# A change to a kernel

A Trainium2 kernel in raw Bass. Each change is traced through the code before it is run; then its result is given, and at the end why.

## The inputs

From the reference program:

~~~python
D_MODEL = 1024
BATCH = 1
SEQ = 512
DEPTH = 2
N_A_LAYERS = DEPTH // 2
N_B_LAYERS = DEPTH - N_A_LAYERS
CONV_WIDTH = 2 * D_MODEL
CONV_KERNEL = 31
N_HEADS = 16
QK_NOPE_DIM = 128
QK_ROPE_DIM = 64
V_HEAD_DIM = 128
KV_LORA_RANK = D_MODEL // 4
Q_LORA_RANK = D_MODEL // 2
ROPE_THETA = 10000.0
Q_BLOCK = 128
LN_EPS = 1e-5
RMS_EPS = 1e-6
MASK_VALUE = -1e30
kernel_name = "yoco_conformer_conv_mla_deepnorm"
_drawn_inputs = setup_inputs
def setup_inputs(seed: int = 0) -> dict:
    key = jax.random.key(seed)
    ks = jax.random.split(key, 20)
    f32 = jnp.float32
    beta = (8.0 * DEPTH) ** -0.25
    E = CONV_WIDTH
    HV = N_HEADS * V_HEAD_DIM
    def dense(k, shape, fan_in, scale=1.0):
        return jax.random.normal(k, shape, f32) * (scale * fan_in ** -0.5)
    def gain(k, shape):
        return 1.0 + 0.02 * jax.random.normal(k, shape, f32)
    def small(k, shape):
        return 0.02 * jax.random.normal(k, shape, f32)
    return {
        "x": jax.random.normal(ks[0], (BATCH, SEQ, D_MODEL), f32),
        "positions": jnp.broadcast_to(jnp.arange(SEQ, dtype=jnp.int32), (BATCH, SEQ)),
        "ln_g": gain(ks[1], (DEPTH, D_MODEL)),
        "ln_b": small(ks[2], (DEPTH, D_MODEL)),
        "a_w_in": dense(ks[3], (N_A_LAYERS, D_MODEL, 3 * E), D_MODEL),
        "a_b_in": small(ks[4], (N_A_LAYERS, 3 * E)),
        "a_conv_w": dense(ks[5], (N_A_LAYERS, CONV_KERNEL, E), CONV_KERNEL),
        "a_conv_b": small(ks[6], (N_A_LAYERS, E)),
        "a_norm_g": gain(ks[7], (N_A_LAYERS, E)),
        "a_norm_b": small(ks[8], (N_A_LAYERS, E)),
        "a_w_out": dense(ks[9], (N_A_LAYERS, E, D_MODEL), E, beta),
        "a_b_out": small(ks[10], (N_A_LAYERS, D_MODEL)),
        "kv_w_down": dense(ks[11], (D_MODEL, KV_LORA_RANK + QK_ROPE_DIM), D_MODEL),
        "kv_norm_g": gain(ks[12], (KV_LORA_RANK,)),
        "kv_w_uk": dense(ks[13], (KV_LORA_RANK, N_HEADS, QK_NOPE_DIM), KV_LORA_RANK),
        "kv_w_uv": dense(ks[14], (KV_LORA_RANK, N_HEADS, V_HEAD_DIM), KV_LORA_RANK),
        "b_w_in": dense(ks[15], (N_B_LAYERS, D_MODEL, Q_LORA_RANK + HV), D_MODEL),
        "b_q_norm_g": gain(ks[16], (N_B_LAYERS, Q_LORA_RANK)),
        "b_w_uq": dense(ks[17], (N_B_LAYERS, Q_LORA_RANK, N_HEADS, QK_NOPE_DIM + QK_ROPE_DIM), Q_LORA_RANK),
        "b_w_out": dense(ks[18], (N_B_LAYERS, HV, D_MODEL), HV, beta),
    }
def setup_inputs(seed=0):
    import zlib
    import numpy as np
    out = dict(_drawn_inputs(seed))
    spreads = {}
    factors = {'a_b_in': 8.0,
     'a_conv_b': 8.0,
     'a_norm_g': 8.0,
     'a_norm_b': 8.0,
     'a_b_out': 4.085,
     'kv_norm_g': 8.0,
     'b_q_norm_g': 8.0}
    for name, (base, spread) in spreads.items():
        noise = np.random.default_rng([zlib.crc32(name.encode()), seed]).standard_normal(out[name].shape)
        drawn = base * np.exp(spread * noise) if base else spread * noise
        out[name] = __import__('jax').numpy.asarray(drawn.astype(out[name].dtype))
    for name, factor in factors.items():
        out[name] = (out[name] * factor).astype(out[name].dtype)
    return out
~~~

## The kernel

This version passes the check below. Parts that the changes do not touch are left out, as marked.

~~~python
from contextlib import ExitStack
import numpy as np
import concourse.bass as bass
from concourse import mybir
F32 = mybir.dt.float32
F32R = mybir.dt.float32r
I32 = mybir.dt.int32
ALU = mybir.AluOpType
ACT = mybir.ActivationFunctionType
P = 128
BANK = 512
DEPTH = 2
D_MODEL = 1024
SEQ = 512
CONV_WIDTH = 2 * D_MODEL
TAPS = 31
PAD = TAPS - 1
N_HEADS = 16
NOPE = 128
ROPE = 64
# ... lines 21 to 28 left out
SM_SCALE = float((NOPE + ROPE) ** -0.5)
# ... lines 30 to 35 left out
PAIRS = N_HEADS // 2
# ... lines 37 to 52 left out
UK = QR + KQ * 2 * ROPE
# ... lines 54 to 69 left out
def wait(eng, semaphore, value):
    if not isinstance(value, int) or value > 0:
        eng.wait_ge(semaphore, value)
def trunk_kernel(nc, x, positions, ln_g, ln_b, a_w_in, a_b_in, a_conv_w, a_conv_b, a_norm_g,
# ... lines 74 to 85 left out
    with ExitStack() as ctx:
        def sem(name):
            return ctx.enter_context(nc.semaphore(name))
# ... lines 89 to 94 left out
        def at(name, base, offset_words, shape, dtype=F32):
            return nc.alloc_sbuf_tensor_at(name, shape, dtype, offset=base + 4 * offset_words)
# ... lines 97 to 101 left out
        TILE = SEQ
        reg_x = region(8 * TILE)
        reg_xt = region(16 * TILE)
        reg_u = region(CT * (SEQ + PAD))
# ... lines 106 to 108 left out
        reg_e = region(4 * TILE)
# ... lines 110 to 144 left out
        u = at("u", reg_u, 0, [P, CT, SEQ + PAD])
# ... lines 146 to 156 left out
        g_hi = at("g_hi", reg_u, 0, [P, CT, SEQ], F32R)
        g_lo = at("g_lo", reg_z, 0, [P, CT, SEQ], F32R)
        csum = at("csum", reg_e, 0, [P, SEQ])
        vsum = at("vsum", reg_e, TILE, [P, SEQ])
        vsum_odd = at("vsum_odd", reg_e, 2 * TILE, [P, SEQ])
        tap_product = [at(f"tap_product{i}", reg_e, (2 + i) * TILE, [P, SEQ]) for i in range(2)]
# ... lines 163 to 174 left out
        b_newton = at("b_newton", reg_xt, 15 * TILE, [P, SEQ])
        b_rstd = at("b_rstd", reg_e, 0, [P, 2, SEQ])
        cq_hi = at("cq_hi", reg_u, 0, [P, KQ, SEQ], F32R)
        cq_lo = at("cq_lo", reg_u, 4 * TILE, [P, KQ, SEQ], F32R)
        ckv_hi = at("ckv_hi", reg_u, 8 * TILE, [P, KV, SEQ], F32R)
        ckv_lo = at("ckv_lo", reg_u, 10 * TILE, [P, KV, SEQ], F32R)
        kr_hi = at("kr_hi", reg_u, 12 * TILE, [P, SEQ], F32R)
        kr_lo = at("kr_lo", reg_u, 13 * TILE, [P, SEQ], F32R)
        qr_raw = at("qr_raw", reg_u, 14 * TILE, [P, SEQ])
        qr_swap = at("qr_swap", reg_u, 15 * TILE, [P, SEQ])
        gate = at("gate", reg_z, 0, [P, N_HEADS, SEQ])
        k_hi = [at(f"k_hi{i}", reg_acc, (0 + i) * TILE, [P, SEQ], F32R) for i in range(2)]
        k_lo = [at(f"k_lo{i}", reg_acc, (2 + i) * TILE, [P, SEQ], F32R) for i in range(2)]
        q_hi = [at(f"q_hi{i}", reg_acc, (4 + i) * TILE, [P, SEQ], F32R) for i in range(2)]
# ... lines 189 to 196 stand in the diff
            return [at(f"{name}{slot}_{n}", base, offset, [P, hi - lo], F32R)
                    for n, ((base, offset), (lo, hi)) in enumerate(zip(places, BUNDLE_PARTS))]
        FIRST = 2
        bundle_hi = [bundle_tiles("bundle_hi", i, [(reg_w, i * BUNDLE), (reg_w, i * BUNDLE + UK)])
                     for i in range(2)]
        bundle_lo = [bundle_tiles("bundle_lo", i, [(reg_w, (2 + i) * BUNDLE), (reg_w, (2 + i) * BUNDLE + UK)])
                     for i in range(2)]
        bundle_hi.append(bundle_tiles("bundle_hi", FIRST, [(reg_x, 2 * (BUNDLE - UK)), (reg_x, 0)]))
        bundle_lo.append(bundle_tiles("bundle_lo", FIRST, [(reg_xt, 8 * TILE + BUNDLE), (reg_x, BUNDLE - UK)]))
        def piece(parts, lo, hi):
            n = 0 if hi <= UK else 1
            return parts[n][:, lo - BUNDLE_PARTS[n][0]:hi - BUNDLE_PARTS[n][0]]
        score_order = (3, 2, 1, 0)
        turn_groups = ((3, ((3, 0),), 1), (1, ((1, 0),), 3), (2, ((2, 0), (0, 3 * P)), 4))
# ... lines 211 to 213 left out
        fg_hi = [at(f"fg_hi{i}", reg_u, i * TILE, [P, SEQ], F32R) for i in range(4)]
        fg_lo = [at(f"fg_lo{i}", reg_u, (4 + i) * TILE, [P, SEQ], F32R) for i in range(4)]
        bank = [ctx.enter_context(nc.psum_tensor(f"bank{i}", [P, BANK], F32)) for i in range(8)]
        x_landed = [sem(f"x_landed{r}") for r in range(RT)]
        small_landed = sem("small_landed")
        w_landed = [sem(f"w_landed{i}") for i in range(RAW_SLOTS)]
        w_hi_ready, w_lo_ready, w_used = sem("w_hi_ready"), sem("w_lo_ready"), sem("w_used")
        ident_ready, consts_ready = sem("ident_ready"), sem("consts_ready")
        vec_turned, taps_turned, vec_ready = sem("vec_turned"), sem("taps_turned"), sem("vec_ready")
        taps_hi_ready, taps_lo_ready, taps_ready = sem("taps_hi_ready"), sem("taps_lo_ready"), sem("taps_ready")
        x_turned, xt_hi_ready, xt_lo_ready = sem("x_turned"), sem("xt_hi_ready"), sem("xt_lo_ready")
        table_step, angles_ready, rope_ready = sem("table_step"), sem("angles_ready"), sem("rope_ready")
        evacuated = sem("evacuated")
        u_ready, pad_ready = sem("u_ready"), sem("pad_ready")
        diag_hi_ready, diag_lo_ready = sem("diag_hi_ready"), sem("diag_lo_ready")
        cu_hi_ready, cu_lo_ready = sem("cu_hi_ready"), sem("cu_lo_ready")
        pe_conv_done, pe_conv_kept = sem("pe_conv_done"), sem("pe_conv_kept")
        product_ready, product_added = sem("product_ready"), sem("product_added")
        tap_done, csum_done, sums_cleared = sem("tap_done"), sem("csum_done"), sem("sums_cleared")
        mean_done, centered, squared, vsum_done, vsum_odd_done, var_done = (
            sem("mean_done"), sem("centered"), sem("squared"), sem("vsum_done"), sem("vsum_odd_done"),
            sem("var_done"))
        var_ready, rstd_cols_ready, rstd_diag_ready, rstd_spread, rstd_ready, stat_step = (
            sem("var_ready"), sem("rstd_cols_ready"), sem("rstd_diag_ready"), sem("rstd_spread"), sem("rstd_ready"),
            sem("stat_step"))
        scaled, silu_done, gated, g_hi_ready, g_lo_ready = (
            sem("scaled"), sem("silu_done"), sem("gated"), sem("g_hi_ready"), sem("g_lo_ready"))
        res_landed, res_scaled, res_ready = sem("res_landed"), sem("res_scaled"), sem("res_ready")
        y_done, y_step, var_row_ready, rstd_row_ready, rstd_step, row_ready = (
            sem("y_done"), sem("y_step"), sem("var_row_ready"), sem("rstd_row_ready"),
            sem("rstd_step"), sem("row_ready"))
        h_turned, ht_copied, ht_hi_ready, ht_lo_ready, ht_lo_pool = (
            sem("h_turned"), sem("ht_copied"), sem("ht_hi_ready"), sem("ht_lo_ready"), sem("ht_lo_pool"))
        b_step, b_sum_done, b_var_ready, b_std_ready, b_rstd_ready = (
            sem("b_step"), sem("b_sum_done"), sem("b_var_ready"),
            sem("b_std_ready"), sem("b_rstd_ready"))
        lat_scaled, lat_hi_ready, lat_lo_ready = sem("lat_scaled"), sem("lat_hi_ready"), sem("lat_lo_ready")
        k_swapped = sem("k_swapped")
# ... lines 252 to 259 stand in the diff
        prob_turned, pt_hi_ready, pt_lo_ready, pv_done, gate_ready = (
            sem("prob_turned"), sem("pt_hi_ready"), sem("pt_lo_ready"), sem("pv_done"), sem("gate_ready"))
        ln_rows_landed = sem("ln_rows_landed")
        stored = sem("stored")
        SMALL_DMAS = 9
        SHARED_TILE = 2
        SHARES = (1, 1, 3, 5)
        assert sum(SHARES) * (ROUNDS - 1) == TAPS - 1 and sum(SHARES) % 2 == 0
        MEAN_AT, VAR_AT = 11, 14
        PROJ_BANK = (7, 5, 6, 7, 5, 5, 6)
        SQUARE_STEPS = (2 * KV - 1, 2 * KV - 1 + 2 * KQ - 1)
        def landed_value(c):
            extra = 16 if isinstance(c, int) and c >= ROPE_CHUNK and (c - ROPE_CHUNK) % RAW_SLOTS == 0 else 0
            return 16 * (c // RAW_SLOTS + 1) + extra
# ... lines 274 to 276 left out
        def heads_loop(eng, step):
            with eng.Fori(0, ROUNDS - 1) as g:
# ... lines 279 to 284 left out
        def _(sp):
            def raw_free(c):
                wait(sp, w_hi_ready, c - RAW_SLOTS + 1)
                wait(sp, w_lo_ready, c - RAW_SLOTS + 1)
            def load_columns(c, slot, source, column, n=P):
                sp.dma_start(w_raw[slot][:].rearrange("p (k m) -> p k m", m=P),
# ... lines 291 to 296 left out
            for r in range(RT):
                sp.dma_start(x_in[:, r, :], x_rows[:, r, :]).then_inc(x_landed[r], 16)
# ... lines 299 to 301 left out
            sp.dma_start(taps_raw[:], a_conv_w[0]).then_inc(small_landed, 16)
            for row, vector, n in ((V_BIN, a_b_in, 3 * CT), (V_CONVB, a_conv_b, CT),
                                   (V_NG, a_norm_g, CT), (V_NB, a_norm_b, CT), (V_QG, b_q_norm_g, KQ)):
                sp.dma_start(vec_raw[row:row + n, :], vector.rearrange("a (n p) -> (a n) p", p=P)
                             ).then_inc(small_landed, 16)
            sp.dma_start(vec_raw[V_KVG:V_KVG + KV, :], kv_norm_g.rearrange("(n p) -> n p", p=P)
                         ).then_inc(small_landed, 16)
            sp.dma_start(freq[:], rope_freq).then_inc(small_landed, 16)
            sp.dma_start(pos_int[:], positions.broadcast_to([P, SEQ])).then_inc(small_landed, 16)
            load_value_gate(0, 1)
            with sp.Fori(1, ROUNDS) as j:
                load_value_gate(j)
            with sp.Fori(0, ROUNDS) as j:
# ... lines 315 to 317 left out
            def load_output_a(k):
                raw_free(OUT0 + k)
                sp.dma_start(w_raw[k % 2][:], w_out_a[k]).then_inc(w_landed[k % 2], 16)
            for k in range(SLOTS):
                load_output_a(k)
            sp.wait_ge(w_used, OUT0)
            sp.dma_start(res[:], x_rows).then_inc(res_landed, 16)
            sp.dma_start(ln_rows[:, 0, :], ln_g[0:1, :].broadcast_to([P, D_MODEL])).then_inc(res_landed, 16)
            sp.dma_start(ln_rows[:, 1, :], ln_b[0:1, :].broadcast_to([P, D_MODEL])).then_inc(res_landed, 16)
            sp.dma_start(ln_rows[:, 2, :], a_b_out.broadcast_to([P, D_MODEL])).then_inc(res_landed, 16)
            for k in range(SLOTS, CT):
                load_output_a(k)
            for n in range(LATENTS):
# ... lines 331 to 334 left out
                elif n == KV:
                    halves = w_raw[c % 2][:].rearrange("p (k b m) -> p b k m", b=2, m=ROPE)
                    for b in range(2):
                        sp.dma_start(halves[:, b], w_down[:, :, KV_RANK:KV_RANK + ROPE]
# ... lines 339 to 344 left out
            sp.wait_ge(evacuated, OUT0 + KV + 1)
            for b in range(4):
                sp.dma_start(k_swap[32 * b:32 * b + 32, :], lat[32 * (b ^ 1):32 * (b ^ 1) + 32, KV, :]
                             ).then_inc(k_swapped, 16)
            with sp.Fori(1, ROUNDS - 1) as j:
                for s in range(ROUND):
                    raw_free(BZ0 + ROUND * j + s)
                    load_columns(None, (BZ0 + s) % 2, w_in_b, Q_RANK + (ROUND * j + s) * P)
            def load_bundle(p):
                wait(sp, bundle_hi_ready, 2 * p)
                wait(sp, bundle_lo_ready, 2 * p)
                for off, source in ((UK, w_uk), (UV, w_uv)):
                    sp.dma_start(bundle_raw[:, off:off + KV * 2 * NOPE].rearrange("p (k m) -> p k m", k=KV),
                                 source[:, :, bass.ds(p * 2 * NOPE, 2 * NOPE)]).then_inc(bundle_landed, 16)
                for e in range(2):
                    qn = bundle_raw[:, QN:BUNDLE].rearrange("p (k e m) -> p e k m", k=KQ, e=2)
                    qr = bundle_raw[:, QR:UK].rearrange("p (k e m) -> p e k m", k=KQ, e=2)
                    sp.dma_start(qn[:, e], w_uq[:, :, bass.ds(2 * p + e, 1), 0:NOPE].rearrange("p k o m -> p k (o m)")
                                 ).then_inc(bundle_landed, 16)
                    sp.dma_start(qr[:, e], w_uq[:, :, bass.ds(2 * p + e, 1), NOPE:NOPE + ROPE].rearrange("p k o m -> p k (o m)")
                                 ).then_inc(bundle_landed, 16)
            def swap_rotary(p):
                sp.wait_ge(qr_kept, p + 1)
                for b in range(4):
                    sp.dma_start(qr_swap[32 * b:32 * b + 32, :], qr_raw[32 * (b ^ 1):32 * (b ^ 1) + 32, :]
                                 ).then_inc(q_swapped, 16)
            for i in range(N_HEADS - ROUND, N_HEADS):
                if i == N_HEADS - 2:
                    sp.wait_ge(lat_scaled, LATENTS)
# ... lines 374 to 385 stand in the diff
                raw_free(c)
                sp.dma_start(w_raw[c % 2][:], w_out_b[k]).then_inc(w_landed[c % 2], 16)
                if k == 1:
                    sp.wait_ge(pv_done, N_HEADS)
                    sp.dma_start(ln_rows_b[:, 0, :], ln_g[1:2, :].broadcast_to([P, D_MODEL])
                                 ).then_inc(ln_rows_landed, 16)
                    sp.dma_start(ln_rows_b[:, 1, :], ln_b[1:2, :].broadcast_to([P, D_MODEL])
                                 ).then_inc(ln_rows_landed, 16)
            for r in range(RT):
                for half in range(HALVES):
                    cols = slice(half * BANK, (half + 1) * BANK)
                    sp.wait_ge(row_ready, HALVES * (RT + r) + half + 1)
                    sp.dma_start(out_rows[:, r, cols], res[:, r, cols]).then_inc(stored, 16)
            sp.wait_ge(stored, 16 * RT * HALVES)
        @block.gpsimd
        def _(pool):
# ... lines 402 to 413 left out
            def split_lo(c, raw, slot):
                pool.wait_ge(w_hi_ready, c + 1)
                wait(pool, w_used, c - SLOTS + 1)
                nc.gpsimd.tensor_tensor(w_lo[slot][:], w_raw[raw][:], w_hi[slot][:].bitcast(F32),
                                        ALU.subtract).then_inc(w_lo_ready, 1)
# ... lines 419 to 450 left out
            def conv_input_lo(j):
                pool.wait_ge(cu_hi_ready, j)
                nc.gpsimd.tensor_tensor(cu_lo[:], u[:, bass.ds(ROUND * j - 1, 1), :].rearrange("p o n -> p (o n)"),
                                        cu_hi[:].bitcast(F32), ALU.subtract).then_inc(cu_lo_ready, 1)
# ... lines 455 to 459 left out
            with pool.Fori(1, ROUNDS) as j:
# ... lines 461 to 493 left out
            def turned_lo(q):
                r, half = q // 2, q % 2
                cut = (slice(None), slice(4 * half, 4 * half + 4), slice(r * P, (r + 1) * P))
                pool.wait_ge(ht_hi_ready, q + 1)
                pool.wait_ge(ht_copied, q + 1)
                nc.gpsimd.tensor_tensor(ht_lo[cut], ht_copy[:, q, :].rearrange("p (k n) -> p k n", k=4),
                                        ht_hi[cut].bitcast(F32), ALU.subtract).then_inc(ht_lo_pool, 1)
            def split_bundle_lo(p, slot, part):
                lo, hi = BUNDLE_PARTS[part]
                pool.wait_ge(bundle_hi_ready, 2 * p + part + 1)
                nc.gpsimd.tensor_tensor(bundle_lo[slot][part][:], bundle_raw[:, lo:hi],
                                        bundle_hi[slot][part][:].bitcast(F32), ALU.subtract
                                        ).then_inc(bundle_lo_ready, 1)
            rstd_of_row(0, 0)
            rstd_of_row(1, 1)
            turned_lo(0)
            rstd_of_row(2, 2)
            turned_lo(1)
            turned_lo(2)
            turned_lo(3)
            split_lo(LAT0, LAT0 % 2, LAT0 % SLOTS)
            rstd_of_row(3, 3)
            for c in range(LAT0 + 1, FIN0):
                split_lo(c, c % 2, c % SLOTS)
# ... lines 518 to 541 stand in the diff
                split_lo(c, c % 2, c % SLOTS)
            for r in range(RT):
                rstd_of_row(RT + r, r)
        @block.scalar
        def _(act):
            def split_hi(c, raw, slot, landed):
                act.wait_ge(w_landed[raw], landed)
                wait(act, w_used, c - SLOTS + 1)
                nc.scalar.activation(w_hi[slot][:], w_raw[raw][:], ACT.Copy).then_inc(w_hi_ready, 1)
            def keep_value_gate(t, s):
                wait(act, u_ready, t - 1)
                act.wait_ge(w_used, 2 * t + 1)
                nc.scalar.activation(val[s % 2][:], bank[2 * s % 4][:], ACT.Identity,
                                     bias=vec[:, bass.ds(V_BIN + t, 1)]).then_inc(evacuated, 1)
# ... lines 556 to 575 left out
            def tap_times_u(k, slot):
                bias = {"bias": vec[:, V_CONVB + SHARED_TILE:V_CONVB + SHARED_TILE + 1]} if isinstance(k, int) and k == 0 else {}
                wait(act, product_added, k)
                nc.scalar.activation(tap_product[slot][:], u[:, SHARED_TILE, bass.ds(k, SEQ)],
                                     ACT.Identity if bias else ACT.Copy,
                                     scale=conv_w[:, bass.ds(k + SHARED_TILE * TAPS, 1)], **bias).then_inc(product_ready, 1)
            def conv_matrices(j, part):
                if part == 0:
                    act.wait_ge(w_used, 2 * ROUND * j - 1)
                for k in range(*((0, TAPS // 2) if part == 0 else (TAPS // 2, TAPS))):
                    nc.scalar.activation(
                        diag_lo[:, k, :], ident[:], ACT.Copy,
                        scale=conv_w_lo[:, bass.ds(j * (ROUND * TAPS) - TAPS + k, 1)].bitcast(F32)
                    ).then_inc(diag_lo_ready, 1)
            def conv_input_hi(j):
                act.wait_ge(u_ready, ROUND * j)
                nc.scalar.activation(cu_hi[:], u[:, bass.ds(ROUND * j - 1, 1), :].rearrange("p o n -> p (o n)"),
                                     ACT.Copy).then_inc(cu_hi_ready, 1)
# ... lines 594 to 598 left out
            for q in range(2 * RT):
                r, half = q // 2, q % 2
                act.wait_ge(x_turned, q + 1)
                nc.scalar.activation(xt_hi[:, 4 * half:4 * half + 4, r * P:(r + 1) * P],
                                     bank[q % 4][:].rearrange("p (k n) -> p k n", k=4), ACT.Copy
# ... lines 604 to 607 left out
            nc.scalar.activation(conv_w_hi[:], bank[4][:, 0:CT * TAPS], ACT.Copy).then_inc(taps_hi_ready, 1)
            act.wait_ge(vec_turned, 1)
            nc.scalar.activation(vec[:], bank[5][:, 0:V_ALL], ACT.Copy).then_inc(vec_ready, 1)
# ... lines 611 to 622 left out
            with act.Fori(1, ROUNDS) as j:
# ... lines 624 to 632 left out
            def square(t):
                act.wait_ge(centered, t + 1)
                wait(act, (vsum_done, vsum_odd_done)[t % 2], t // 2 - 1)
# ... lines 636 to 641 left out
            def branch_hi(k):
                act.wait_ge(gated, k + 1)
                nc.scalar.activation(g_hi[:, k, :], acc[:, k, :], ACT.Copy).then_inc(g_hi_ready, 1)
# ... lines 645 to 660 left out
            nc.scalar.activation(rstd_a[:], bank[7][:], ACT.Copy).then_inc(rstd_ready, 1)
# ... lines 662 to 670 left out
            for k in range(SLOTS, CT):
                output_split(k)
                if 5 <= k < 5 + RT:
                    r = k - 5
                    act.wait_ge(res_landed, 64)
                    nc.scalar.activation(res[:, r, :], res[:, r, :], ACT.Copy, scale=ALPHA
                                         ).then_inc(res_scaled, 1)
            act.wait_ge(g_lo_ready, CT)
            for q in range(2 * RT):
# ... lines 680 to 684 left out
                nc.scalar.activation(ht_hi[:, 4 * half:4 * half + 4, r * P:(r + 1) * P],
                                     bank[q][:].rearrange("p (k n) -> p k n", k=4), ACT.Copy
                                     ).then_inc(ht_hi_ready, 1)
                if q < RT:
                    nc.scalar.activation(ht_copy[:, q, :], bank[q][:], ACT.Copy).then_inc(ht_copied, 1)
            def keep_latent(n):
                act.wait_ge(w_used, LAT0 + n + 1)
                nc.scalar.activation(lat[:, n, :], bank[n % 4][:], ACT.Copy).then_inc(evacuated, 1)
            def keep_gate(i):
                act.wait_ge(w_used, BZ0 + i + 1)
                nc.scalar.activation(gate[:, i, :], bank[(LATENTS + i) % 4][:], ACT.Silu).then_inc(evacuated, 1)
            def latent_hi(m, out_ap, in_ap):
                act.wait_ge(lat_scaled, m + 1)
                nc.scalar.activation(out_ap, in_ap, ACT.Copy).then_inc(lat_hi_ready, 1)
            def split_bundle_hi(p, slot, part):
                lo, hi = BUNDLE_PARTS[part]
                act.wait_ge(bundle_landed, 96 * (p + 1))
                wait(act, proj_done, 7 * (p - 1))
                nc.scalar.activation(bundle_hi[slot][part][:], bundle_raw[:, lo:hi], ACT.Copy
# ... lines 704 to 714 stand in the diff
                    m = n - SLOTS
                    if m < LATENTS:
                        keep_latent(m)
                    else:
                        keep_gate(m - LATENTS)
                split_hi(c, c % 2, c % SLOTS, landed_value(c))
                if n == LATENTS + 7:
                    act.wait_ge(b_var_ready, 2)
                    nc.scalar.activation(b_std[:], b_var[:], ACT.Sqrt).then_inc(b_std_ready, 1)
                if n == LATENTS + 10:
                    for k in range(KV):
                        latent_hi(k, ckv_hi[:, k, :], lat[:, k, :])
                    latent_hi(KV, kr_hi[:], lat[:, KV, :])
# ... lines 728 to 738 left out
            def keep_values(p, slot):
                for half in range(2):
                    act.wait_ge(proj_done, 7 * p + half + 2)
                    nc.scalar.activation(v_hi[slot][:, 2 * half:2 * half + 2, :],
                                         bank[PROJ_BANK[1 + half]][:].rearrange("p (t n) -> p t n", t=2), ACT.Copy
                                         ).then_inc(proj_hi_ready, 1)
            def keep_head(p, e):
                for n, tile in ((0, k_hi), (1, q_hi)):
                    act.wait_ge(proj_done, 7 * p + 3 + 2 * e + n + 1)
                    nc.scalar.activation(tile[e][:], bank[PROJ_BANK[3 + 2 * e + n]][:], ACT.Copy
# ... lines 749 to 757 left out
            def transposed_hi(h):
                for g, (from_bank, group, _) in enumerate(turn_groups):
                    act.wait_ge(prob_turned, 3 * h + g + 1)
                    for b, first in group:
                        nc.scalar.activation(pt_hi[:, 0:b + 1, b * P:(b + 1) * P],
                                             bank[from_bank][:, first:first + (b + 1) * P].rearrange(
                                                 "p (k n) -> p k n", k=b + 1), ACT.Copy).then_inc(pt_hi_ready, 1)
# ... lines 765 to 774 left out
            def head(g, s):
                h = ROUND * g + s
                exps(h)
                if s % 2 == 1:
                    p = 2 * g + (s + 1) // 2
                    if not isinstance(p, int) or p < PAIRS:
# ... lines 781 to 783 left out
                    if not isinstance(p, int) or p < PAIRS - 1:
                        for part in range(2):
                            split_bundle_hi(p + 1, ((s + 1) // 2 + 1) % 2, part)
                else:
                    keep_head(2 * g + s // 2, 1)
                    p = 2 * g + s // 2 + 1
                    if not isinstance(p, int) or p < PAIRS:
# ... lines 791 to 794 left out
            act.wait_ge(proj_done, 7 * PAIRS)
            for k in range(CT):
# ... lines 797 to 799 left out
                wait(act, w_used, c - SLOTS + 1)
                nc.scalar.activation(fg_hi[k % 4][:], gate[:, k, :], ACT.Copy).then_inc(g_hi_ready, 1)
        @block.vector
        def _(dve):
            nc.vector.memset(csum[:], 0.0).then_inc(sums_cleared, 1)
            nc.vector.memset(vsum[:], 0.0).then_inc(sums_cleared, 1)
            for q in range(2 * RT):
                r, half = q // 2, q % 2
                dve.wait_ge(xt_hi_ready, q + 1)
                cut = (slice(None), slice(4 * half, 4 * half + 4), slice(r * P, (r + 1) * P))
                nc.vector.tensor_tensor(xt_lo[cut], bank[q % 4][:].rearrange("p (k n) -> p k n", k=4),
                                        xt_hi[cut].bitcast(F32), ALU.subtract).then_inc(xt_lo_ready, 1)
# ... lines 812 to 832 left out
            nc.vector.tensor_tensor(conv_w_lo[:], bank[4][:, 0:CT * TAPS], conv_w_hi[:].bitcast(F32),
                                    ALU.subtract).then_inc(taps_lo_ready, 1)
# ... lines 835 to 856 left out
            def add_to_csum(t, n):
                wait(dve, csum_done, n)
# ... lines 859 to 878 left out
            with dve.Fori(1, ROUNDS - 1) as j:
# ... lines 880 to 884 left out
            for t in range(CT + 2):
# ... lines 886 to 889 left out
                if t >= 2 and t % 2 == 0:
                    dve.wait_ge(squared, t - 1)
                    wait(dve, vsum_done, t // 2 - 1)
# ... lines 893 to 917 left out
            def branch_lo(t):
                dve.wait_ge(g_hi_ready, t + 1)
                nc.vector.tensor_tensor(g_lo[:, t, :], acc[:, t, :], g_hi[:, t, :].bitcast(F32), ALU.subtract
# ... lines 921 to 928 left out
            def row_norm(n, r, rows, scale, meanwhile=None):
                halves = [res[:, r, half * BANK:(half + 1) * BANK] for half in range(HALVES)]
                cols = [slice(half * BANK, (half + 1) * BANK) for half in range(HALVES)]
# ... lines 932 to 943 left out
                for half in range(HALVES):
                    nc.vector.scalar_tensor_tensor(out=halves[half], in0=halves[half], scalar=mean_var[:, r, 0:1],
                                                   in1=rows[:, 0, cols[half]], op0=ALU.subtract, op1=ALU.mult
                                                   ).then_inc(y_step, 1)
                dve.wait_ge(rstd_row_ready, n + 1)
                for half in range(HALVES):
                    dve.wait_ge(y_step, 6 * n + 5 + half)
                    nc.vector.scalar_tensor_tensor(out=halves[half], in0=halves[half], scalar=rstd_row[:, r, 1:2],
                                                   in1=rows[:, 1, cols[half]], op0=ALU.mult, op1=ALU.add
                                                   ).then_inc(row_ready, 1)
            dve.wait_ge(res_ready, RT)
            def turned_lo(r):
                for q in (2 * r, 2 * r + 1):
                    cut = (slice(None), slice(4 * (q % 2), 4 * (q % 2) + 4), slice(r * P, (r + 1) * P))
                    dve.wait_ge(ht_hi_ready, q + 1)
                    nc.vector.tensor_tensor(ht_lo[cut], bank[q][:].rearrange("p (k n) -> p k n", k=4),
                                            ht_hi[cut].bitcast(F32), ALU.subtract).then_inc(ht_lo_ready, 1)
# ... lines 961 to 998 left out
            for m in range(LATENTS):
                dve.wait_ge(lat_hi_ready, m + 1)
                hi, lo = ((ckv_hi[:, m, :], ckv_lo[:, m, :]) if m < KV else (kr_hi[:], kr_lo[:]) if m == KV
                          else (cq_hi[:, m - KV - 1, :], cq_lo[:, m - KV - 1, :]))
                nc.vector.tensor_tensor(lo, lat[:, m, :], hi.bitcast(F32), ALU.subtract).then_inc(lat_lo_ready, 1)
            def mask_scores(h):
                for i, b in enumerate(score_order):
                    n = (b + 1) * P
                    dve.wait_ge(scores_done, RT * h + i + 1)
                    nc.vector.memset(waited[:, b:b + 1], 0.0)
                    nc.vector.tensor_tensor_reduce(prob[:, prob_at[b] * P:prob_at[b] * P + n], bank[i % 2][:, 0:n],
                                                   mask[:, SEQ - n:SEQ], 1.0, MAX_START, ALU.add, ALU.max,
                                                   top[:, b:b + 1]).then_inc(masked, 1)
                    if i % 2 == 1:
                        dve.wait_ge(masked, RT * h + i + 1)
                        nc.vector.tensor_scalar(neg_top[:, b:b + 2], top[:, b:b + 2], -SM_SCALE, None, ALU.mult
                                                ).then_inc(neg_top_ready, 1)
            def normalise(h):
                for half, blocks in enumerate((score_order[:2], score_order[2:])):
                    dve.wait_ge(exp_done, RT * h + 2 * half + 2)
                    pair = slice(min(blocks), min(blocks) + 2)
                    nc.vector.reciprocal(inv_denom[:, pair], denom[:, pair]).then_inc(inv_ready, 1)
                    dve.wait_ge(inv_ready, 2 * h + half + 1)
                    for b in blocks:
# ... lines 1023 to 1028 stand in the diff
                    cut = (slice(None), slice(2 * half, 2 * half + 2), slice(None))
                    nc.vector.tensor_tensor(v_lo[slot][cut], bank[PROJ_BANK[1 + half]][:].rearrange("p (t n) -> p t n", t=2),
                                            v_hi[slot][cut].bitcast(F32), ALU.subtract).then_inc(proj_lo_ready, 1)
            def head_lo(p, e):
                for n, (hi, lo) in enumerate(((k_hi, k_lo), (q_hi, q_lo))):
                    dve.wait_ge(proj_hi_ready, 6 * p + 2 + 2 * e + n + 1)
                    nc.vector.tensor_tensor(lo[e][:], bank[PROJ_BANK[3 + 2 * e + n]][:], hi[e][:].bitcast(F32),
                                            ALU.subtract).then_inc(proj_lo_ready, 1)
            def transposed_lo(h):
                n = 0
                for from_bank, group, _ in turn_groups:
                    n += len(group)
                    dve.wait_ge(pt_hi_ready, RT * h + n)
                    for b, first in group:
                        cut = (slice(None), slice(0, b + 1), slice(b * P, (b + 1) * P))
                        nc.vector.tensor_tensor(pt_lo[cut], bank[from_bank][:, first:first + (b + 1) * P].rearrange(
                            "p (k n) -> p k n", k=b + 1), pt_hi[cut].bitcast(F32), ALU.subtract
                        ).then_inc(pt_lo_ready, 1)
            def gate_head(h):
                dve.wait_ge(pv_done, h + 1)
# ... lines 1049 to 1054 stand in the diff
            head_lo(0, 1)
            mask_scores(0)
            normalise(0)
            pair_lo(1, 1)
            transposed_lo(0)
            def head(g, s):
                h = ROUND * g + s
                mask_scores(h)
                if s % 2 == 1:
# ... lines 1064 to 1069 stand in the diff
                    gate_head(h - 1)
                    normalise(h)
                    head_lo(2 * g + s // 2, 1)
                    p = 2 * g + s // 2 + 1
                    if not isinstance(p, int) or p < PAIRS:
                        pair_lo(p, (s // 2 + 1) % 2)
                transposed_lo(h)
            dve.wait_ge(evacuated, OUT0 + LATENTS + N_HEADS)
            heads_loop(dve, head)
            gate_head(N_HEADS - 1)
            for k in range(CT):
                dve.wait_ge(g_hi_ready, CT + k + 1)
                nc.vector.tensor_tensor(fg_lo[k % 4][:], gate[:, k, :], fg_hi[k % 4][:].bitcast(F32), ALU.subtract
                                        ).then_inc(g_lo_ready, 1)
# ... lines 1084 to 1087 left out
        def _(pe):
# ... lines 1089 to 1096 left out
            for r in range(RT):
                pe.wait_ge(x_landed[r], 16)
                for half in range(2):
                    q = 2 * r + half
                    wait(pe, xt_lo_ready, q - 3)
# ... lines 1102 to 1113 left out
            def columns(c, slot, out_bank, bank_free, hi, lo):
                pe.wait_ge(w_hi_ready, c + 1)
                pe.wait_ge(w_lo_ready, c + 1)
                wait(pe, evacuated, bank_free)
# ... lines 1118 to 1139 left out
            with pe.Fori(1, ROUNDS) as j:
# ... lines 1141 to 1158 left out
            def output_projection(c0, hi, lo, ring, banks_free, after=None):
                def tile(k, r, half):
                    c = c0 + k
                    cut = slice(r * P, (r + 1) * P)
                    cols = slice(half * BANK, (half + 1) * BANK)
                    return product(bank[2 * r + half][:],
                                   [(hi(k)[:, cut], lo(k)[:, cut], w_hi[c % SLOTS][:, cols], w_lo[c % SLOTS][:, cols])],
# ... lines 1166 to 1216 left out
            most, rest = slice(0, (RT - 1) * P), slice((RT - 1) * P, SEQ)
            def latent(n, cut):
# ... lines 1219 to 1221 left out
                parts = [(w_hi[c % SLOTS][:, k * P:(k + 1) * P], w_lo[c % SLOTS][:, k * P:(k + 1) * P],
                          ht_hi[:, k, cut], ht_lo[:, k, cut]) for k in range(KD)]
                return product(bank[n][:, cut], parts, True, True)
# ... lines 1225 to 1246 left out
            with pe.Fori(1, ROUNDS - 1) as j:
                gate_round(j)
            def project_pair(p, slot):
                bh, bl = bundle_hi[slot], bundle_lo[slot]
                pe.wait_ge(bundle_lo_ready, 2 * p + 1)
                wait(pe, proj_lo_ready, 6 * p - 3)
                cols = [(QR + k * 2 * ROPE, QR + (k + 1) * 2 * ROPE) for k in range(KQ)]
# ... lines 1254 to 1256 left out
                for half in range(2):
                    wait(pe, proj_lo_ready, 6 * p - 1 + half)
                    for t in range(2):
                        cut = slice((2 * half + t) * P, (2 * half + t + 1) * P)
                        last = product(bank[PROJ_BANK[1 + half]][:, t * 2 * V_DIM:(t + 1) * 2 * V_DIM],
                                       [(ckv_hi[:, k, cut], ckv_lo[:, k, cut], piece(bh, *cols[k]), piece(bl, *cols[k]))
                                        for k in range(KV)], True, True)
                    last.then_inc(proj_done, 1)
            def project_head(p, e, slot):
                bh, bl = bundle_hi[slot], bundle_lo[slot]
                pe.wait_ge(bundle_lo_ready, 2 * p + 2)
                if e == 0:
                    pe.wait_ge(qr_kept, p + 1)
                else:
                    pe.wait_ge(proj_lo_ready, 6 * p + 4)
                cols = [(UK + k * 2 * NOPE + e * NOPE, UK + k * 2 * NOPE + (e + 1) * NOPE) for k in range(KV)]
                product(bank[PROJ_BANK[3 + 2 * e]][:],
                        [(piece(bh, *cols[k]), piece(bl, *cols[k]), ckv_hi[:, k, :], ckv_lo[:, k, :]) for k in range(KV)],
                        True, True).then_inc(proj_done, 1)
                pe.wait_ge(proj_lo_ready, 6 * p + 1 + e)
                cols = [(QN + k * 2 * NOPE + e * NOPE, QN + k * 2 * NOPE + (e + 1) * NOPE) for k in range(KQ)]
                product(bank[PROJ_BANK[4 + 2 * e]][:],
                        [(piece(bh, *cols[k]), piece(bl, *cols[k]), cq_hi[:, k, :], cq_lo[:, k, :]) for k in range(KQ)],
# ... lines 1280 to 1287 stand in the diff
                    wait(pe, masked, RT * h + i - 1)
# ... lines 1289 to 1297 stand in the diff
                    for b, first in group:
                        for k in range(b + 1):
                            last = nc.tensor.transpose(bank[to_bank][:, first + k * P:first + (k + 1) * P],
                                                       prob[:, (prob_at[b] + k) * P:(prob_at[b] + k + 1) * P],
                                                       ident[:])
                    last.then_inc(prob_turned, 1)
            def attend(h, e, slot):
                pe.wait_ge(pt_lo_ready, RT * (h + 1))
                wait(pe, gate_ready, h)
                cols = slice(e * V_DIM, (e + 1) * V_DIM)
                for k in range(RT):
                    last = product(bank[4][:, k * P:], [(v_hi[slot][:, k, cols], v_lo[slot][:, k, cols],
                                                        pt_hi[:, k, k * P:], pt_lo[:, k, k * P:])],
                                   k == 0, k == RT - 1)
# ... lines 1312 to 1322 left out
            def head(g, s):
                h = ROUND * g + s
                scores(h, 2 * g + s // 2, s % 2, (s // 2) % 2)
                if s % 2 == 1:
                    p = 2 * g + (s + 1) // 2
                    if not isinstance(p, int) or p < PAIRS:
                        project_head(p, 0, ((s + 1) // 2) % 2)
                    attend(h - 1, (s - 1) % 2, ((s - 1) // 2) % 2)
                else:
# ... lines 1332 to 1334 left out
                    if not isinstance(p, int) or p < PAIRS:
# ... lines 1336 to 1344 left out
def kernel(**inputs):
# ... lines 1346 to 1351 left out
    pair = _np.arange(0, ROPE, 2, dtype=_np.float32) / _np.float32(ROPE)
    table = _np.ones((P, 2), _np.float32)
    table[:, 0] = _np.tile(_np.power(_np.float32(ROPE_THETA), -pair), 4)
    table[:, 1] = _np.tile(_np.repeat(_np.array([-1.0, 1.0], _np.float32), ROPE // 2), 2)
# ... lines 1356 to 1361 left out
~~~

## The check

Each version is built for the chip and then run in the instruction-level simulator with its race detector on. The run must end, and the outputs must be finite and agree with the reference within bounds. A version can fail by a data race, a semaphore race, a deadlock, NaN or inf, wrong values, a read of memory that it has not written, or a refusal by the build. The simulator fills memory that was never written with NaN and refuses most reads of bytes that still belong to an earlier tile.

## Change 1, to the kernel above

~~~diff
--- before.py
+++ after.py
@@ -189,8 +189,10 @@
         q_lo = [at(f"q_lo{i}", reg_acc, (6 + i) * TILE, [P, SEQ], F32R) for i in range(2)]
         v_hi = [at(f"v_hi{i}", reg_acc, (8 + 2 * i) * TILE, [P, RT, 2 * V_DIM], F32R) for i in range(2)]
         v_lo = [at(f"v_lo{i}", reg_acc, (12 + 2 * i) * TILE, [P, RT, 2 * V_DIM], F32R) for i in range(2)]
-        qr_hi = [at(f"qr_hi{i}", reg_e, i * TILE, [P, SEQ], F32R) for i in range(2)]
-        qr_lo = [at(f"qr_lo{i}", reg_e, (2 + i) * TILE, [P, SEQ], F32R) for i in range(2)]
+        qr_lo = at("qr_lo", reg_u, 15 * TILE, [P, SEQ], F32R)
+        qr_stack = [[at(f"qr_stack{i}_{e}", reg_e, (2 * i + e) * TILE, [P, SEQ], F32R) for e in range(2)]
+                    for i in range(2)]
+        head_rows = (slice(0, ROPE), slice(ROPE, 2 * ROPE))
         bundle_raw = at("bundle_raw", reg_xt, 8 * TILE, [P, BUNDLE])
         prob_at = [0, 1, 3, 6]
         def bundle_tiles(name, slot, places):
@@ -252,8 +254,9 @@
         bundle_landed, bundle_hi_ready, bundle_lo_ready = (
             sem("bundle_landed"), sem("bundle_hi_ready"), sem("bundle_lo_ready"))
         proj_done, proj_hi_ready, proj_lo_ready = sem("proj_done"), sem("proj_hi_ready"), sem("proj_lo_ready")
-        qr_kept, q_swapped, rope_step, qr_rotated, qr_hi_ready, qr_lo_ready = (
-            sem("qr_kept"), sem("q_swapped"), sem("rope_step"), sem("qr_rotated"), sem("qr_hi_ready"), sem("qr_lo_ready"))
+        qr_kept, q_swapped, rope_step, qr_rotated, qr_hi_ready, qr_split, qr_lo_ready = (
+            sem("qr_kept"), sem("q_swapped"), sem("rope_step"), sem("qr_rotated"), sem("qr_hi_ready"),
+            sem("qr_split"), sem("qr_lo_ready"))
         scores_done, masked, neg_top_ready, exp_done, inv_ready, prob_ready = (
             sem("scores_done"), sem("masked"), sem("neg_top_ready"), sem("exp_done"),
             sem("inv_ready"), sem("prob_ready"))
@@ -374,12 +377,21 @@
                     load_bundle(0)
                 raw_free(BZ0 + i)
                 load_columns(None, (BZ0 + i) % 2, w_in_b, Q_RANK + i * P)
+            def move_rotary_lo(p, slot):
+                sp.wait_ge(qr_split, 2 * p + 2)
+                for e in range(2):
+                    sp.dma_start(qr_stack[slot][e][head_rows[1 - e], :].bitcast(F32), qr_lo[head_rows[e], :].bitcast(F32)
+                                 ).then_inc(qr_lo_ready, 16)
             load_bundle(1)
             swap_rotary(0)
-            with sp.Fori(1, PAIRS - 1) as p:
-                load_bundle(p + 1)
-                swap_rotary(p)
+            move_rotary_lo(0, 0)
+            with sp.Fori(0, PAIRS // 2 - 1) as i:
+                for e in range(1, 3):
+                    load_bundle(2 * i + e + 1)
+                    swap_rotary(2 * i + e)
+                    move_rotary_lo(2 * i + e, e % 2)
             swap_rotary(PAIRS - 1)
+            move_rotary_lo(PAIRS - 1, (PAIRS - 1) % 2)
             sp.wait_ge(proj_done, 7 * PAIRS)
             for k in range(CT):
                 c = FIN0 + k
@@ -518,24 +530,21 @@
                 if c == FIN0 - 3:
                     split_bundle_lo(0, FIRST, 0)
             split_bundle_lo(0, FIRST, 1)
-            def rotate(p, slot):
+            def rotate(p):
                 pool.wait_ge(q_swapped, 64 * (p + 1))
                 nc.gpsimd.tensor_tensor(qr_raw[:], qr_raw[:], cos[:], ALU.mult).then_inc(rope_step, 1)
                 nc.gpsimd.tensor_tensor(qr_swap[:], qr_swap[:], sin[:], ALU.mult).then_inc(rope_step, 1)
                 pool.wait_ge(rope_step, 2 * p + 2)
                 nc.gpsimd.tensor_tensor(qr_raw[:], qr_raw[:], qr_swap[:], ALU.add).then_inc(qr_rotated, 1)
-                pool.wait_ge(qr_hi_ready, p + 1)
-                nc.gpsimd.tensor_tensor(qr_lo[slot][:], qr_raw[:], qr_hi[slot][:].bitcast(F32), ALU.subtract
-                                        ).then_inc(qr_lo_ready, 1)
-            rotate(0, 0)
+            rotate(0)
             for part in range(2):
                 split_bundle_lo(1, 1, part)
             with pool.Fori(0, PAIRS // 2 - 1) as i:
                 for e in range(2):
-                    rotate(2 * i + e + 1, (e + 1) % 2)
+                    rotate(2 * i + e + 1)
                     for part in range(2):
                         split_bundle_lo(2 * i + e + 2, e, part)
-            rotate(PAIRS - 1, (PAIRS - 1) % 2)
+            rotate(PAIRS - 1)
             pool.wait_ge(proj_done, 7 * PAIRS)
             for k in range(CT):
                 c = FIN0 + k
@@ -704,11 +713,14 @@
                                      ).then_inc(bundle_hi_ready, 1)
             def keep_rotary(p):
                 act.wait_ge(proj_done, 7 * p + 1)
-                wait(act, qr_lo_ready, p)
+                wait(act, qr_lo_ready, 32 * p)
                 nc.scalar.activation(qr_raw[:], bank[PROJ_BANK[0]][:], ACT.Copy).then_inc(qr_kept, 1)
             def rotary_hi(p, slot):
                 act.wait_ge(qr_rotated, p + 1)
-                nc.scalar.activation(qr_hi[slot][:], qr_raw[:], ACT.Copy).then_inc(qr_hi_ready, 1)
+                for e in range(2):
+                    rows = head_rows[e]
+                    nc.scalar.activation(qr_stack[slot][e][rows, :], qr_raw[rows, :], ACT.Copy
+                                         ).then_inc(qr_hi_ready, 1)
             for n in range(SLOTS, LATENTS + N_HEADS):
                 c = LAT0 + n
                 if n >= SLOTS:
@@ -1023,6 +1035,12 @@
                         block_ = prob[:, prob_at[b] * P:(prob_at[b] + b + 1) * P]
                         nc.vector.tensor_scalar(block_, block_, inv_denom[:, b:b + 1], None, ALU.mult
                                                 ).then_inc(prob_ready, 1)
+            def rotary_lo(p, slot):
+                for e in range(2):
+                    rows = head_rows[e]
+                    dve.wait_ge(qr_hi_ready, 2 * p + e + 1)
+                    nc.vector.tensor_tensor(qr_lo[rows, :], qr_raw[rows, :], qr_stack[slot][e][rows, :].bitcast(F32),
+                                            ALU.subtract).then_inc(qr_split, 1)
             def pair_lo(p, slot):
                 for half in range(2):
                     dve.wait_ge(proj_hi_ready, 6 * p + half + 1)
@@ -1049,6 +1067,7 @@
                 tile = gate[:, bass.ds(h, 1), :].rearrange("p o n -> p (o n)")
                 nc.vector.tensor_tensor(tile, bank[4][:], tile, ALU.mult).then_inc(gate_ready, 1)
             dve.wait_ge(consts_ready, 4)
+            rotary_lo(0, 0)
             dve.wait_ge(w_used, FIN0)
             pair_lo(0, 0)
             head_lo(0, 0)
@@ -1064,6 +1083,7 @@
                     normalise(h)
                     p = 2 * g + (s + 1) // 2
                     if not isinstance(p, int) or p < PAIRS:
+                        rotary_lo(p, ((s + 1) // 2) % 2)
                         head_lo(p, 0)
                     gate_head(h - 1)
                 else:
@@ -1280,8 +1300,7 @@
                         True, True).then_inc(proj_done, 1)
             def scores(h, p, e, slot):
                 pe.wait_ge(proj_lo_ready, 6 * p + 4 + 2 * e)
-                pe.wait_ge(qr_lo_ready, p + 1)
-                half = slice(e * ROPE, (e + 1) * ROPE)
+                half, stack = head_rows[e], qr_stack[slot][e]
                 for i, b in enumerate(score_order):
                     n = (b + 1) * P
                     cut = slice(b * P, n)
@@ -1289,9 +1308,12 @@
                     if i == 1:
                         wait(pe, pt_lo_ready, RT * h - 2)
                     product(bank[i % 2][:, 0:n],
-                            [(q_hi[e][:, cut], q_lo[e][:, cut], k_hi[e][:, 0:n], k_lo[e][:, 0:n]),
-                             (qr_hi[slot][half, cut], qr_lo[slot][half, cut], kr_hi[half, 0:n], kr_lo[half, 0:n])],
-                            True, True).then_inc(scores_done, 1)
+                            [(q_hi[e][:, cut], q_lo[e][:, cut], k_hi[e][:, 0:n], k_lo[e][:, 0:n])], True, False)
+                    if i == 0:
+                        pe.wait_ge(qr_lo_ready, 32 * p + 32)
+                    nc.tensor.matmul(bank[i % 2][:, 0:n], stack[half, cut], kr_lo[half, 0:n], start=False, stop=False)
+                    nc.tensor.matmul(bank[i % 2][:, 0:n], stack[:, cut], kr_hi[:, 0:n], start=False, stop=True
+                                     ).then_inc(scores_done, 1)
             def turn(h):
                 for to_bank, group, normalised in turn_groups:
                     pe.wait_ge(prob_ready, RT * h + normalised)
~~~

### Trace

1. Hunks in order.
 - Tiles: `qr_hi`/`qr_lo` pairs in `reg_e` become `qr_stack[i][e]` at `(2*i+e)*TILE`. A single `qr_lo` goes at `reg_u, 15*TILE`, and `head_rows` is new.
 - Semaphores: `qr_split` is added.
 - SP: `move_rotary_lo` sends two DMAs per pair, adding 32 to `qr_lo_ready`. The pair loop is unrolled by two.
 - Pool: `rotate` loses its wait on `qr_hi_ready` and the subtract.
 - Act: `keep_rotary` waits for `32 * p`. `rotary_hi` writes two half tiles, two increments.
 - Vector: `rotary_lo` subtracts two halves and increments `qr_split` twice. It is called at the start and in odd `s`.
 - PE: `scores` issues one `product`, then a 64-row matmul and a 128-row matmul. The wait moves inside `i == 0`.

2. Arithmetic. Head e=0 has hi in `qr_stack[slot][0]` rows 0:64, and the DMA puts `qr_lo[0:64]` in rows 64:128. Head e=1 is the mirror. `stack[half]` times `kr_lo[half]` is hi·lo. `stack[:, cut]` times `kr_hi[:]` is hi·hi plus lo·hi, provided both halves of `kr_hi` hold the same key. The weight load `for b in range(2)` copies the same `w_down` rope columns to both halves. The table tiles 32 frequencies four times and the signs twice, and `k_swap` exchanges 32-row blocks within each half. The halves are equal, so the three terms are complete.

3. Accumulation. `product(..., True, False)` opens the group, in the form `attend` uses with `k == 0, k == RT - 1`. The next two matmuls have `start=False` over the same columns of `bank[i % 2]`, so they add where the bits are set, as the Trainium skill's PSUM page states. A wait between them touches no bank. The increment of `scores_done` sits on the last one, and matmuls complete in program order by the TensorE page. Could row tiles collide? The 64-row matmuls of one score group use one row range, and the other matmuls span all rows; the next head's use the other range in the same banks, behind PE's wait on `masked`, which Vector signals after its wait on `scores_done`.

4. Operand rules. Act writes rows starting at 0 or 64. The Vector subtract reads `qr_raw[rows]` and `qr_stack[...][rows]`, both starting at the same partition, so no quadrant mismatch arises. The DMA views both ends as F32 with `.bitcast(F32)`, so it is no cast, which SP could not issue. The bytes were already written as F32R by Vector. Slices step partitions in dim 0 only.

5. `qr_lo` and `qr_swap` are the same bytes. Is that a race? For pair p, Pool's add reads `qr_swap` and signals `qr_rotated`; Act waits for p+1, then signals `qr_hi_ready`; Vector waits `2*p+e+1` and writes `qr_lo`. The write follows the read. The next write of `qr_swap` is `swap_rotary(p+1)`, behind `qr_kept` p+2, behind `keep_rotary(p+1)` waiting `qr_lo_ready` at 32(p+1), meaning both move DMAs have landed and finished reading. For p=0, `qr_lo_ready` must be 32 before `keep_rotary(1)`; for p=6, 224 before pair 7. Both directions are ordered.

6. `qr_raw`: `keep_rotary(p+1)` overwrites what Vector reads in `rotary_lo(p)`. The DMAs start only at `qr_split` 2p+2, so 32(p+1) implies both subtracts completed. The removed Pool wait on `qr_hi_ready` used to hold Pool's next in-place multiply; `q_swapped` at 64(p+2) comes after `qr_kept` p+2 and does this now.

7. Stack slot reuse. `rotary_hi(2)` writes slot 0, last read by scores of heads 0 and 1. `keep_rotary(2)` waits `proj_done` 15. That increment comes from the pair projection that PE's even head 2 issues after `scores(2)`, and PE order puts the scores of heads 0 and 1 before it. The body is partly left out (lines 1332 to 1344), but the printed `if` sits after the odd branch and `scores` opens `head`. The lo-row DMAs follow Act through `qr_hi_ready` and `qr_split`, so they too are after those reads. Slots cover tiles 0,1 and 2,3 and do not overlap.

8. `b_rstd` occupies `reg_e` tiles 0 and 1, and pair 0 now writes both. Its use is in scaling the latents. `rotary_hi(0)` follows `proj_done` 1, whose matmuls read the scaled and split `cq` tiles. The Act conversions wait `lat_scaled` m+1 for each m, so the reads should be over. The PE wait on `lat_lo_ready` is in lines left out.

9. Semaphore counts. `qr_lo_ready` runs 32, 64, ..., 256. Can increments of pair p+1 help a wait for 32(p+1)? They need `qr_split` 2p+3 or more, behind `keep_rotary(p+1)`, itself behind 32(p+1). No partial mix is possible. `qr_split` reaches 2p+2 only through Vector's two subtracts. `qr_hi_ready` has one printed waiter, adjusted to `2*p+e+1`.

10. SP loop: i=0 gives load 2, swap 1, move 1 slot 1; then load 3, swap 2, move 2 slot 0. i=2 ends with load 7, swap 6, move 6 slot 0. The tail does swap 7, move 7 slot 1. All eight pairs are covered, with slot parity p % 2. Vector in odd s: s=1 is p=2g+1 slot 1, s=3 is p=2g+2 slot 0. This matches.

11. Is there a cycle at the start? Vector sits in `rotary_lo(0, 0)` before `pair_lo(0, 0)`. It needs Act's `rotary_hi(0)`, Pool's `rotate(0)`, SP's `swap_rotary(0)`, `qr_kept` 1 and `proj_done` 1. PE's `project_pair(0)` has waits of -3, -1 and 0 on `proj_lo_ready`, all skipped, and `keep_values(0)` needs only `proj_done` 3. If Act ran `keep_head(0, 0)` first, it would want `proj_done` 5, which PE issues after `proj_lo_ready` 1 from the blocked `pair_lo`. That order lies in lines 728 to 738 and 765 to 774, left out; no printed line shows such a cycle.

12. Steady state. Vector's `rotary_lo(1)` in head 1 needs `rotary_hi(1)`, `rotate(1)`, `swap_rotary(1)`. SP reaches that after `move_rotary_lo(0)` and `load_bundle(2)`, which needs bundle 1 split (4 and 4). Pool splits it right after `rotate(0)`. PE needs 64 only in `scores(2)`. Its `project_head(1, 0)` needs `proj_lo_ready` 7, given by `pair_lo(1, 1)` before head 1. The chain always points to an earlier head or to an earlier step of the same head. In the last round p = 8 is skipped on Vector.

13. Forecast. Every printed chain closes. The riskiest access is Vector writing `qr_lo` over `qr_swap`, closed by `act.wait_ge(qr_rotated, p + 1)` before and `wait(act, qr_lo_ready, 32 * p)` after. The remaining doubt is the hidden Act start order. A pass is expected.

Verdict before the run: it passes the check (chance of passing: 83 in 100).

### Result

The version passed the check.

## Why change 1 passed

A near version failed with a data race:

~~~text
RaceCondition: Serialization hazard (Pool instruction with Q7 core 0 reading SBUF partitions 64-79 then Pool instruction with Q7 core 4 reading SBUF partitions 64-79): the earlier instruction is Pool instruction #188 and engine Pool is only synchronized with Pool instructions through #186 when the current instruction issues; two Q7 cores both reading, or both writing, the same 16 SBUF partitions at the same time can corrupt data and hang the Pool engine (seen on trn2 hardware). Make the Pool engine wait for the earlier instruction's completion before it issues the current one.
Earlier instruction:
[cut]
~~~

From that version to this one (the hunks that bear on the fault; 4 others are left out):

~~~diff
--- before.py
+++ after.py
@@ -538,18 +537,13 @@
                 pool.wait_ge(rope_step, 2 * p + 2)
                 nc.gpsimd.tensor_tensor(qr_raw[:], qr_raw[:], qr_swap[:], ALU.add).then_inc(qr_rotated, 1)
-                for e in range(2):
-                    rows = head_rows[e]
-                    pool.wait_ge(qr_hi_ready, 2 * p + e + 1)
-                    nc.gpsimd.tensor_tensor(qr_lo[rows, :], qr_raw[rows, :], qr_stack[slot][e][rows, :].bitcast(F32),
-                                            ALU.subtract).then_inc(qr_split, 1)
-            rotate(0, 0)
+            rotate(0)
             for part in range(2):
                 split_bundle_lo(1, 1, part)
             with pool.Fori(0, PAIRS // 2 - 1) as i:
                 for e in range(2):
-                    rotate(2 * i + e + 1, (e + 1) % 2)
+                    rotate(2 * i + e + 1)
                     for part in range(2):
                         split_bundle_lo(2 * i + e + 2, e, part)
-            rotate(PAIRS - 1, (PAIRS - 1) % 2)
+            rotate(PAIRS - 1)
             pool.wait_ge(proj_done, 7 * PAIRS)
             for k in range(CT):
@@ -1042,4 +1036,10 @@
                         nc.vector.tensor_scalar(block_, block_, inv_denom[:, b:b + 1], None, ALU.mult
                                                 ).then_inc(prob_ready, 1)
+            def rotary_lo(p, slot):
+                for e in range(2):
+                    rows = head_rows[e]
+                    dve.wait_ge(qr_hi_ready, 2 * p + e + 1)
+                    nc.vector.tensor_tensor(qr_lo[rows, :], qr_raw[rows, :], qr_stack[slot][e][rows, :].bitcast(F32),
+                                            ALU.subtract).then_inc(qr_split, 1)
             def pair_lo(p, slot):
                 for half in range(2):
@@ -1068,4 +1068,5 @@
                 nc.vector.tensor_tensor(tile, bank[4][:], tile, ALU.mult).then_inc(gate_ready, 1)
             dve.wait_ge(consts_ready, 4)
+            rotary_lo(0, 0)
             dve.wait_ge(w_used, FIN0)
             pair_lo(0, 0)
@@ -1083,4 +1084,5 @@
                     p = 2 * g + (s + 1) // 2
                     if not isinstance(p, int) or p < PAIRS:
+                        rotary_lo(p, ((s + 1) // 2) % 2)
                         head_lo(p, 0)
                     gate_head(h - 1)
~~~

The change splits the rotary low part into rows 0:64 and 64:128, and the engine doing that is the delicate choice. Here it is Vector: `nc.vector.tensor_tensor(qr_lo[rows, :], qr_raw[rows, :], ...)`. Pool's `rotate(p)` keeps only the three full-height operations.

The near version ran the half-height subtracts on Pool. A Pool instruction counts its Q7 cores from the operand's start partition, so for rows 64:128 core 0 reads partitions 64-79. In a full-height instruction core 4 reads them. The message names that pair, core 0 then core 4, and says Pool was synchronized only through #186 while the earlier instruction was #188. The later instruction is likely the following `split_bundle_lo`, which waits for `bundle_hi_ready` and not for the second subtract. Different buffers do not help, because the rule concerns the partitions.

The deciding rule comes from the message. The Trainium skill adds that consecutive Pool instructions are no barrier between cores. The kernel before the change subtracted full height on Pool, so core and partitions stayed matched.

The Vector subtract stays ordered against its neighbours by `dve.wait_ge(qr_hi_ready, 2 * p + e + 1)` before it, by `sp.wait_ge(qr_split, 2 * p + 2)` before the moves, and by `wait(act, qr_lo_ready, 32 * p)` before `qr_raw` is rewritten.

On a chip. No chip run of this version is shown, and a pass in the simulator leaves that open.

The trace in hindsight. The forecast was right. Steps 5 and 6 decided it, closing the `qr_lo`/`qr_swap` overlay and the reuse of `qr_raw`. The trace saw the subtract leave Pool but never asked which Q7 core serves partitions 64-79 in a half-height Pool instruction, the hazard of the near version.

Step 9 is false in "They need `qr_split` 2p+3 or more": the moves of pair p+1 wait for 2(p+1)+2 = 2p+4. Its conclusion stands.

Step 11 left the Scalar start order open, and step 8 left a wait on `lat_lo_ready` open; both rest on left-out lines. The pass shows that no start-up deadlock and no reported `b_rstd` race occurred in the simulator. Step 7 also leaned on the left-out body of the even branch.

To carry over. When work on part of the partitions is given to Pool or taken from it, compare each Pool operand's start partition with its neighbours' and find a wait on the earlier instruction's own completion where different cores would touch the same 16 partitions, even if the buffers differ.
